# A change to a kernel

A Trainium2 kernel in Tile for eight cores. Each change is traced through the code before it is run; then its result is given, and at the end why.

## The inputs

From the reference program:

~~~python
D_MODEL = 2048
BATCH = 1
SEQ = 256
DEPTH = 1
CHUNK = 64
CONV_WIDTH = 1024
CONV_K = 3
HG_HEADS = 8
HG_DK = 128
HG_DV = 128
HG_WIDTH = HG_HEADS * HG_DK
HG_CHUNK = 16
ATT_HEADS = 8
ATT_DH = 128
ATT_WIDTH = ATT_HEADS * ATT_DH
ATT_LEFT_CHUNKS = 8
BAND = ATT_LEFT_CHUNKS + 1
MAX_REL_DIST = 256
D_FF = 4 * D_MODEL
PLE_DIM = 256
N_BRANCH = 3
EPS = 1e-6
LB_FLOOR = 1e-30
MASK_VALUE = -1e30
IN_COLS = 3 * CONV_WIDTH + 4 * HG_WIDTH + 3 * ATT_WIDTH + N_BRANCH * D_MODEL
kernel_name = "hybrid_gated_conv_hgrn2_chunkattn_encoder"
_drawn_inputs = setup_float32
def setup_float32(seed: int = 0) -> dict:
    key = jax.random.key(0)
    ks = jax.random.split(key, 20)
    f32 = jnp.float32
    def nrm(k, shape, scale):
        return jax.random.normal(k, shape, f32) * scale
    return {
        "x": nrm(ks[0], (BATCH, SEQ, D_MODEL), 1.0),
        "p": nrm(ks[1], (DEPTH, BATCH, SEQ, PLE_DIM), 1.0),
        "w_in": nrm(ks[2], (DEPTH, D_MODEL, IN_COLS), D_MODEL ** -0.5),
        "conv_w": nrm(ks[3], (DEPTH, CONV_K, CONV_WIDTH), CONV_K ** -0.5),
        "hg_lb_logits": nrm(ks[4], (DEPTH, HG_WIDTH), 0.5),
        "hg_norm_g": 1.0 + nrm(ks[5], (DEPTH, HG_DV), 0.02),
        "att_rel_bias": nrm(ks[6], (DEPTH, ATT_HEADS, 2 * MAX_REL_DIST + 1), 0.2),
        "w_branch": nrm(ks[7], (DEPTH, N_BRANCH, CONV_WIDTH, D_MODEL), CONV_WIDTH ** -0.5),
        "w_o": nrm(ks[8], (DEPTH, D_MODEL, D_MODEL), D_MODEL ** -0.5),
        "w_ff1": nrm(ks[9], (DEPTH, D_MODEL, D_FF), D_MODEL ** -0.5),
        "w_ff2": nrm(ks[10], (DEPTH, D_FF, D_MODEL), D_FF ** -0.5),
        "w_ple_in": nrm(ks[11], (DEPTH, PLE_DIM, D_MODEL), PLE_DIM ** -0.5),
        "w_ple_gate": nrm(ks[12], (DEPTH, D_MODEL, D_MODEL), D_MODEL ** -0.5),
        "g_mix": 1.0 + nrm(ks[13], (DEPTH, D_MODEL), 0.02),
        "g_ff": 1.0 + nrm(ks[14], (DEPTH, D_MODEL), 0.02),
        "g_ple": 1.0 + nrm(ks[15], (DEPTH, D_MODEL), 0.02),
        "g_final": 1.0 + nrm(ks[16], (D_MODEL,), 0.02),
    }
def setup_float32(seed=0):
    import zlib
    import numpy as np
    out = dict(_drawn_inputs(seed))
    spreads = {}
    factors = {'hg_norm_g': 8.0, 'att_rel_bias': 4.234, 'g_ff': 3.489, 'g_ple': 8.0, 'g_final': 2.904}
    for name, (base, spread) in spreads.items():
        noise = np.random.default_rng([zlib.crc32(name.encode()), seed]).standard_normal(out[name].shape)
        drawn = base * np.exp(spread * noise) if base else spread * noise
        out[name] = __import__('jax').numpy.asarray(drawn.astype(out[name].dtype))
    for name, factor in factors.items():
        out[name] = (out[name] * factor).astype(out[name].dtype)
    return out
def setup_inputs():
    return {k: jnp.asarray(v).astype(jnp.bfloat16) for k, v in setup_float32(0).items()}
~~~

## The kernel

This version passes the check below.

~~~python
import ml_dtypes
import numpy as np
from concourse import bass, mybir
F32 = mybir.dt.float32
BF = mybir.dt.bfloat16
AF = mybir.ActivationFunctionType
OP = mybir.AluOpType
AX = mybir.AxisListType.X
GROUPS = [list(range(8))]
EPS = 1e-6
LOG_FLOOR = float(np.log(np.float32(1e-30)))
LN_SET = "natural_log_exp_and_others"
TANH_SET = "exp_and_others"
def input_shard_spec():
    c = ("core_a", "core_b", "hbm")
    return {
        "w_branch": (None, None, None, c),
        "w_o": (None, None, c),
        "w_ff1": (None, None, c),
        "w_ff2": (None, c, None),
        "w_ple_in": (None, None, c),
        "w_ple_gate": (None, None, c),
        "conv_w": (None, None, c),
        "att_rel_bias": (None, c, None),
        "g_ff": (None, c),
        "g_ple": (None, c),
        "g_final": (c,),
    }
def _consts():
    s = np.arange(128)[:, None]
    t = np.arange(128)[None, :]
    level = np.where(t > s, np.floor(np.log2(np.maximum(s ^ t, 1))), -1.0)
    level = np.where(s == t, 7.0, level)
    blocks = [(s == t), level, (s + t == 127)]
    return np.concatenate([x.astype(ml_dtypes.bfloat16) for x in blocks], axis=1)
def kernel(tc, ins, outs):
    nc = tc.nc
    out = outs[0]
    PE, V, S, P = nc.tensor, nc.vector, nc.scalar, nc.gpsimd
    w_in = ins["w_in"]
    ET = mybir.EngineType
    SPE, ACT, PEE, POOL, DVE = ET.SP, ET.Activation, ET.PE, ET.Pool, ET.DVE
    with (
        tc.sbuf_pool(name="keep", bufs=1) as kp,
        tc.sbuf_pool(name="wts", bufs=16) as wp,
        tc.sbuf_pool(name="tmp", bufs=2) as tp,
        tc.psum_pool(name="pmm", bufs=5) as pm,
        tc.psum_pool(name="paux", bufs=3) as pa,
    ):
        def keep(shape, dt, name, tag=None):
            return kp.tile(shape, dt, name=name, tag=tag or name)
        def mm_tile(shape, dt=F32):
            return pm.tile(shape, dt, name="mm", tag="mm")
        def aux_tile(shape, dt=F32):
            return pa.tile(shape, dt, name="aux", tag="aux")
        stream = []
        depth = [8.0]
        def sync_dep(a, b):
            tc.add_manual_dep(
                a.ins, b.ins.name, mybir.DependencyInfo(mybir.DependencyClass.Sync, mybir.DependencyReason.DATA),
                reason="order",
            )
        def wload(dst, src, after=None, cost=1.56):
            d = nc.sync.dma_start(out=dst, in_=src)
            if after is not None:
                sync_dep(d, after)
            queued = cost
            for e, c in reversed(stream):
                queued += c
                if queued > depth[0]:
                    sync_dep(d, e)
                    break
            stream.append((d, cost))
        def wtile(c):
            w = wp.tile([128, 2048], BF, name="w", tag="w")
            return w[:].rearrange("p (k c) -> p k c", c=c)
        def load_cols(src, after=None, c=256, parts=1):
            v = wtile(c)
            s3 = src.rearrange("(k p) c -> p k c", p=128)
            n = 2048 // c // parts
            for i in range(parts):
                wload(v[:, i * n:(i + 1) * n], s3[:, i * n:(i + 1) * n], after[i] if isinstance(after, list) else after, 1.56 / parts)
            return v
        yga = [keep([128, 8, 256], BF, f"yga{i}") for i in range(3)]
        rcv = keep([128, 8, 256], BF, "rcv")
        mga = [keep([128, 8, 256], BF, f"mga{t}") for t in range(2)]
        hga = [keep([128, 8, 256], BF, f"hga{t}") for t in range(2)]
        pga = yga[:2]
        h2ga = hga
        h3a = mga
        ssa = [keep([128, 8], F32, f"ssa{t}") for t in range(2)]
        ss2a = [keep([128, 8], F32, f"ss2a{t}") for t in range(2)]
        ss3a = [keep([128, 16], F32, f"ss3a{t}") for t in range(2)]
        shared1 = [x[:] for x in yga + [rcv] + mga + hga + ssa + ss2a + ss3a]
        cst_d = nc.inline_tensor(_consts(), name="consts")
        xt = keep([128, 2, 2048], BF, "xt", "rA")
        ident = keep([128, 128], BF, "ident")
        vecs = keep([24, 128], BF, "vecs")
        ones = keep([128, 128], BF, "ones")
        V.memset(ones[:], 1.0)
        eps = keep([128, 1], F32, "eps")
        V.memset(eps[:], EPS)
        nfl = keep([128, 1], F32, "nfl")
        V.memset(nfl[:], -LOG_FLOOR)
        one1 = keep([128, 1], F32, "one1")
        V.memset(one1[:], 1.0)
        ones_f = keep([128, 256], F32, "ones_f")
        V.memset(ones_f[:], 1.0)
        u = keep([128, 258], F32, "u")
        V.memset(u[:, 0:2], 0.0)
        cst = keep([128, 2, 128], BF, "cst")
        level, anti = cst[:, 0], cst[:, 1]
        mask = keep([128, 8, 128], BF, "mask")
        BT = keep([128, 256], BF, "BT")
        gfin = keep([128, 256], BF, "gfin")
        wpi = keep([128, 2, 256], BF, "wpi")
        pt_in = keep([128, 2, 256], BF, "pt_in")
        xo = keep([128, 2, 256], BF, "xo")
        W = {}
        with (
            tc.manual_schedule(engines={SPE, ACT, PEE, POOL, DVE}),
            tc.collective(replica_groups=GROUPS, shared_outs=shared1, sems=29) as cc,
        ):
            sems = list(cc.sems)
            def bcast(dst, src, acq, **kw):
                sem = sems.pop()
                inc = cc.remote_dma_broadcast_einops(dst, src, remote_sem=sem, **kw)
                cc.wait_inc(sem, inc, acquire=[acq])
            def gather(dst, src):
                bcast(dst, src, dst, repeat="R p f -> S p R f")
            def gather1(dst, src):
                bcast(dst.rearrange("p (r f) -> p r f", r=8), src, dst, repeat="R p f -> S p R f")
            S.preload_act_table_set(LN_SET)
            x3 = ins["x"][0, :, :].rearrange("(t p) c -> p t c", p=128)
            wload(xt[:, :, 0:1024], x3[:, :, 0:1024])
            nc.sync.dma_start(out=ident[:], in_=cst_d[:, 0:128])
            nc.sync.dma_start(out=vecs[0:16, :], in_=ins["g_mix"][0, :].rearrange("(k p) -> k p", p=128))
            pid = nc.sync.partition_id()
            def load_head(n, g):
                v = wtile(128)
                wload(v, w_in[0, :, bass.ds(pid * 128 + g * 1024, 128)].rearrange("(k p) c -> p k c", p=128), cost=2.9)
                W[n] = v
            def load_gate(b, after=None, hks=(0, 1)):
                base = 10240 + 2048 * b
                W.setdefault(("gate", b), [])
                for hk in hks:
                    v = wtile(256)
                    wload(v, w_in[0, hk * 1024:(hk + 1) * 1024, bass.ds(pid * 256 + base, 256)].rearrange("(k p) c -> p k c", p=128), after)
                    W["gate", b].append(v)
            gcol = (pid + 1 + (pid + 5) // 8) * 1024
            def load_grp(p, j):
                W["grp", p, j] = load_cols(w_in[0, j * 512:(j + 1) * 512, bass.ds(gcol + p * 512, 512)], c=512)
            load_grp(0, 0)
            wload(xt[:, :, 1024:2048], x3[:, :, 1024:2048])
            load_grp(0, 1)
            load_grp(0, 2)
            load_head("hf", 4)
            nc.sync.dma_start(out=cst[:], in_=cst_d[:, 128:384].rearrange("p (b t) -> p b t", b=2))
            for lo, src in ((16, ins["g_ff"][0, :]), (18, ins["g_ple"][0, :])):
                nc.sync.dma_start(out=vecs[lo:lo + 2, :], in_=src.rearrange("(k p) -> k p", p=128))
            nc.sync.dma_start(out=vecs[20:23, :], in_=ins["conv_w"][0, :, :])
            nc.sync.dma_start(out=vecs[23:24, :], in_=ins["hg_norm_g"][0, :].rearrange("(o p) -> o p", o=1))
            load_grp(0, 3)
            for j in range(4):
                load_grp(1, j)
            load_gate(2)
            rb_ap = ins["att_rel_bias"][0, 0, :]
            nc.sync.dma_start(out=BT[:], in_=bass.AP(tensor=rb_ap.tensor, offset=rb_ap.offset + 129, ap=[[1, 128], [1, 256]]))
            load_head("cb", 0)
            load_gate(1, None, (0,))
            warm = aux_tile([128, 128])
            for _ in range(30):
                PE.matmul(warm[:], ones[:], ones[:], start=True, stop=True)
            pv = aux_tile([128, 16], BF)
            PE.transpose(pv[:], vecs[0:16, :], ident[0:16, 0:16])
            gmf = keep([128, 16], F32, "gmf")
            V.tensor_copy(gmf[:], pv[:])
            xT = keep([128, 16, 256], BF, "xT", "rX")
            xN = keep([128, 16, 256], BF, "xN", "rX2")
            pss0 = [mm_tile([128, 256]) for _ in range(4)]
            def grp(p, j, pss):
                x_ = xN if p else xT
                kd = [(k, d) for k in range(j * 4, j * 4 + 4) for d in range(4)]
                for k, d in sorted(kd, key=lambda e: e[1]) if j == 3 else kd:
                    PE.matmul(pss[d][:], W["grp", p, j][:, k % 4, d * 128:(d + 1) * 128], x_[:, k, :], start=k == 0, stop=k == 15)
            def transposed(q, t, split):
                pt = aux_tile([128, 4, 128], BF)
                for k in range(4):
                    c = q * 4 + k
                    PE.transpose(pt[:, k, :], xt[:, t, c * 128:(c + 1) * 128], ident[:])
                tt = slice(t * 128, (t + 1) * 128)
                if split:
                    V.tensor_tensor(xT[:, q * 4:q * 4 + split, tt], pt[:, 0:split], gmf[:, q * 4:q * 4 + split].unsqueeze(2).to_broadcast([128, split, 128]), OP.mult)
                for k in range(split, 4):
                    S.activation(xT[:, q * 4 + k, tt], pt[:, k, :], AF.Copy, scale=gmf[:, q * 4 + k:q * 4 + k + 1])
            for q, t, split in ((0, 0, 4), (0, 1, 1), (1, 0, 4), (1, 1, 2)):
                transposed(q, t, split)
            grp(0, 0, pss0)
            for q, t, split in ((2, 0, 4), (2, 1, 1), (3, 0, 4), (3, 1, 2)):
                transposed(q, t, split)
            jj = keep([128, 2048], BF, "junk", "rB")
            dgs = []
            NA = 1024
            for t in range(2):
                ss = tp.tile([128, 2], F32, name="ss")
                V.scalar_tensor_tensor(out=jj[:, NA:], in0=xt[:, t, NA:], scalar=1.0, in1=xt[:, t, NA:], op0=OP.mult, op1=OP.mult, accum_out=ss[:, 1:2])
                V.tensor_scalar(out=ss[:, 1:2], in0=ss[:, 1:2], scalar1=1.0 / 2048, scalar2=EPS, op0=OP.mult, op1=OP.add)
                S.activation(jj[:, 0:NA], xt[:, t, 0:NA], AF.Square, accum_out=ss[:, 0:1])
                st = tp.tile([128, 1], F32, name="st")
                S.activation(st[:], ss[:, 0:1], AF.Ln, bias=ss[:, 1:2], scale=1.0 / 2048)
                r = tp.tile([128, 1], F32, name="r")
                S.activation(r[:], st[:], AF.Exp, scale=-0.5)
                dgs.append(r)
            for t in range(2):
                dg = keep([128, 128], F32, f"dgx{t}")
                V.tensor_scalar(out=dg[:], in0=ident[:], scalar1=dgs[t][:], scalar2=None, op0=OP.mult)
                dgs[t] = dg
            R = keep([128, 256], F32, "R")
            def proj_T(w):
                ps = mm_tile([128, 256])
                for k in range(16):
                    PE.matmul(ps[:], w[:, k, :], xN[:, k, :], start=k == 0, stop=k == 15)
                return ps
            gt = keep([128, 3, 2, 256], F32, "gt")
            def gate_mm(b, cb, ps=None, ks=range(16)):
                ps = ps or mm_tile([128, 256])
                for k in ks:
                    PE.matmul(ps[:], W["gate", b][k // 8][:, k % 8, cb * 128:(cb + 1) * 128], xN[:, k, :], start=k == 0, stop=k == 15)
                return ps
            vT = keep([128, 24], F32, "vT")
            gff, gple, cw = vT[:, 16:18], vT[:, 18:20], vT[:, 20:23]
            ngh = keep([128, 1], F32, "ngh")
            grp(0, 1, pss0)
            grp(0, 2, pss0)
            ps_zr, psR = aux_tile([128, 256]), aux_tile([128, 256])
            for k in range(16):
                if k == 6:
                    for t in range(2):
                        PE.matmul(psR[:, t * 128:(t + 1) * 128], ones_f[:, 0:128], dgs[t][:], start=True, stop=True)
                PE.matmul(ps_zr[:], W["hf"][:, k, :], xT[:, k, :], start=k == 0, stop=k == 15)
            V.tensor_copy(R[:], psR[:])
            for q in range(4):
                P.tensor_tensor(xN[:, q * 4:(q + 1) * 4], xT[:, q * 4:(q + 1) * 4], R[:].unsqueeze(1).to_broadcast([128, 4, 256]), OP.mult)
            ps_z = keep([128, 256], F32, "z")
            V.tensor_tensor(ps_z[:], ps_zr[:], R[:], OP.mult)
            pv2 = aux_tile([128, 24], BF)
            PE.transpose(pv2[:], vecs[:], ident[0:24, 0:24])
            V.tensor_copy(vT[:], pv2[:])
            for l in range(8):
                V.tensor_scalar(out=mask[:, l], in0=level, scalar1=float(l), scalar2=None, op0=OP.is_equal)
            grp(0, 3, pss0)
            az = keep([128, 256], F32, "az")
            ls = keep([128, 256], F32, "ls")
            lk = keep([128, 256], F32, "lk")
            kb = keep([128, 256], BF, "kb")
            Gc = keep([128, 256], F32, "Gc")
            S.activation(az[:], ps_z[:], AF.Abs)
            S.activation(az[:], az[:], AF.Exp, scale=-1.0)
            S.activation(az[:], az[:], AF.Ln, bias=one1[:])
            V.scalar_tensor_tensor(out=ls[:], in0=ps_z[:], scalar=0.0, in1=az[:], op0=OP.min, op1=OP.subtract)
            S.activation(az[:], ls[:], AF.Abs, bias=nfl[:])
            S.activation(az[:], az[:], AF.Exp, scale=-1.0)
            S.activation(az[:], az[:], AF.Ln, bias=one1[:])
            V.tensor_tensor(lk[:], ls[:], ps_z[:], OP.subtract)
            V.scalar_tensor_tensor(out=az[:], in0=ls[:], scalar=LOG_FLOOR, in1=az[:], op0=OP.max, op1=OP.add)
            S.activation(kb[:], lk[:], AF.Exp)
            V.tensor_tensor_scan(Gc[:], ones_f[:], az[:], 0.0, OP.mult, OP.add)
            V.tensor_scalar(out=ngh[:], in0=vT[:, 23:24], scalar1=0.5, scalar2=None, op0=OP.mult)
            snd0 = keep([128, 8, 256], BF, "snd0", "rB")
            for d in range(4):
                V.tensor_tensor(snd0[:, d, :], pss0[d][:], R[:], OP.mult)
            D = keep([128, 8, 256], F32, "D", "rD")
            EX = keep([128, 2, 8, 256], BF, "EX", "rA")
            E, X = EX[:, 0], EX[:, 1]
            def half(a, b, side):
                return a.rearrange("p (n two b) -> p n two b", two=2, b=b)[:, :, side, :]
            for l in range(8):
                b = 1 << l
                edge = half(Gc[:], b, 0)[:, :, b - 1:b].to_broadcast([128, 128 // b, b])
                V.tensor_tensor(half(D[:, l, :], b, 0), edge, half(Gc[:], b, 0), OP.subtract)
                V.tensor_tensor(half(D[:, l, :], b, 1), half(Gc[:], b, 1), edge, OP.subtract)
            def x_side(side, m):
                for l in range(8):
                    b = 1 << l
                    V.tensor_tensor(half(X[:, l, :], b, side), half(E[:, l, :], b, side), half(m, b, side), OP.mult)
            pss1 = [mm_tile([128, 256])] + [aux_tile([128, 256]) for _ in range(3)]
            for j in range(4):
                grp(1, j, pss1)
            S.activation(E[:, 0:4], D[:, 0:4], AF.Exp)
            for d in range(4):
                if d % 2:
                    ev = V.tensor_copy(snd0[:, 4 + d, :], pss1[d][:])
                else:
                    S.copy(snd0[:, 4 + d, :], pss1[d][:])
            S.activation(E[:, 4:8], D[:, 4:8], AF.Exp)
            S.preload_act_table_set(TANH_SET)
            x_side(0, kb[:])
            mark = ev
            load_gate(1, mark, (1,))
            depth[0] = 3.95
            load_gate(0)
            for b in (2, 0, 1):
                W["br", b] = load_cols(ins["w_branch"][0, b, :, :])
            W["o"] = [load_cols(ins["w_o"][0, 0:1024, :])]
            bcast(rcv[:], snd0[:].rearrange("p r t -> p (r t)"), rcv[:], rearrange="R p (S f) -> S p R f")
            r_cc, r_ch, qb, r_hi, r_hg, r_aq, r_ak, r_av = [rcv[:, i, :] for i in range(8)]
            def do_gate(b, cb):
                ps = gate_mm(b, cb)
                S.activation(gt[:, b, cb, :], ps[:], AF.Tanh, scale=0.5)
            def gate_fin(b, cb):
                V.tensor_scalar(out=gt[:, b, cb], in0=gt[:, b, cb], scalar1=0.5, scalar2=0.5, op0=OP.mult, op1=OP.add)
            do_gate(2, 0)
            do_gate(2, 1)
            gate_fin(2, 0)
            V.memset(BT[0:64, 0:64], -1e30)
            qT = keep([128, 256], BF, "qT")
            V.tensor_scalar(out=qT[:], in0=r_aq, scalar1=128.0 ** -0.5, scalar2=None, op0=OP.mult)
            x_side(1, qb)
            pvt = aux_tile([128, 4, 128], BF)
            for n, src in enumerate((r_hi, r_av)):
                for t in range(2):
                    PE.transpose(pvt[:, n * 2 + t, :], src[:, t * 128:(t + 1) * 128], ident[:])
            vv = keep([128, 4, 128], BF, "vv")
            v, v2 = vv[:, 0:2], vv[:, 2:4]
            thg = keep([128, 256], F32, "thg")
            S.activation(thg[:], r_hg, AF.Tanh, scale=0.5)
            sums = keep([128, 2], F32, "sums")
            pss_l, nms = [], []
            for t in range(2):
                n = 128 * (t + 1)
                pss = aux_tile([128, n])
                PE.matmul(pss[:], qT[:, t * 128:(t + 1) * 128], r_ak[:, 0:n], start=True, stop=False)
                if t == 1:
                    PE.matmul(pss[:, 0:128], BT[:, 128:256], anti, start=False, stop=False)
                PE.matmul(pss[:, n - 128:n], BT[:, 0:128], anti, start=False, stop=True)
                nm = tp.tile([128, 1], F32, name="nm")
                V.tensor_reduce(out=nm[:], in_=pss[:], axis=AX, op=OP.max, negate=True)
                pss_l.append(pss)
                nms.append(nm)
            pes = []
            for t in range(2):
                n = 128 * (t + 1)
                pe = tp.tile([128, 256], F32, name="pexp")
                S.activation(pe[:, 0:n], pss_l[t][:], AF.Exp, bias=nms[t][:], accum_out=sums[:, t:t + 1])
                pes.append(pe)
            S.copy(vv[:], pvt[:])
            As = []
            AM = keep([128, 2, 8, 128], BF, "AM", "rB")
            for t in range(2):
                Am = AM[:, t]
                for q4 in range(2):
                    psA = mm_tile([128, 4, 128])
                    for j in range(4):
                        l = q4 * 4 + j
                        if l < 7:
                            xx = X[:, l, t * 128:(t + 1) * 128]
                            PE.matmul(psA[:, j, :], xx, xx, start=True, stop=True)
                        else:
                            PE.matmul(psA[:, j, :], kb[:, t * 128:(t + 1) * 128], qb[:, t * 128:(t + 1) * 128], start=True, stop=True)
                    V.tensor_tensor(Am[:, q4 * 4:(q4 + 1) * 4, :], psA[:], mask[:, q4 * 4:(q4 + 1) * 4, :], OP.mult)
            psx = mm_tile([128, 128])
            PE.matmul(psx[:], X[:, 7, 0:128], X[:, 7, 128:256], start=True, stop=True)
            Ax = keep([128, 128], BF, "Ax")
            S.copy(Ax[:], psx[:])
            S.preload_act_table_set(LN_SET)
            ps_cb = proj_T(W["cb"])
            cbs = keep([128, 256], F32, "ccs")
            S.copy(cbs[:], ps_cb[:])
            Pn = []
            for t in range(2):
                n = 128 * (t + 1)
                ri = tp.tile([128, 1], F32, name="ri")
                V.reciprocal(ri[:], sums[:, t:t + 1])
                pn = keep([128, n], BF, f"pn{t}")
                V.tensor_scalar(out=pn[:], in0=pes[t][:, 0:n], scalar1=ri[:], scalar2=None, op0=OP.mult)
                Pn.append(pn)
            V.tensor_tensor(AM[:, :, 0:4], AM[:, :, 0:4], AM[:, :, 4:8], OP.add)
            V.tensor_tensor(AM[:, :, 0:2], AM[:, :, 0:2], AM[:, :, 2:4], OP.add)
            As = keep([128, 2, 128], BF, "As")
            V.tensor_tensor(As[:], AM[:, :, 0], AM[:, :, 1], OP.add)
            V.scalar_tensor_tensor(out=thg[:], in0=thg[:], scalar=1.0, in1=r_hg, op0=OP.add, op1=OP.mult)
            ps_g10 = gate_mm(1, 0)
            ppt = aux_tile([128, 3, 128], BF)
            PE.transpose(ppt[:, 0, :], Pn[0][:], ident[:])
            PE.transpose(ppt[:, 1, :], Pn[1][:, 0:128], ident[:])
            PE.transpose(ppt[:, 2, :], Pn[1][:, 128:256], ident[:])
            PT = keep([128, 3, 128], BF, "PT")
            S.copy(PT[:], ppt[:])
            V.tensor_tensor(u[:, 2:258], r_cc, r_ch, OP.mult)
            cv = keep([128, 256], F32, "cv")
            V.tensor_scalar(out=cv[:], in0=u[:, 0:256], scalar1=cw[:, 0:1], scalar2=None, op0=OP.mult)
            V.scalar_tensor_tensor(out=cv[:], in0=u[:, 1:257], scalar=cw[:, 1:2], in1=cv[:], op0=OP.mult, op1=OP.add)
            V.scalar_tensor_tensor(out=cv[:], in0=u[:, 2:258], scalar=cw[:, 2:3], in1=cv[:], op0=OP.mult, op1=OP.add)
            ycv = keep([128, 256], BF, "ycv")
            V.tensor_tensor(ycv[:], cv[:], cbs[:], OP.mult)
            pso = aux_tile([128, 256])
            PE.matmul(pso[:, 0:128], v[:, 0, :], As[:, 0], start=True, stop=True)
            PE.matmul(pso[:, 128:256], v[:, 1, :], As[:, 1], start=True, stop=False)
            PE.matmul(pso[:, 128:256], v[:, 0, :], Ax[:], start=False, stop=True)
            osq = keep([128, 256], BF, "osq")
            S.activation(osq[:], pso[:], AF.Square)
            oc = keep([128, 256], F32, "oc")
            V.scalar_tensor_tensor(out=oc[:], in0=pso[:], scalar=ngh[:], in1=thg[:], op0=OP.mult, op1=OP.mult)
            ps_g11 = gate_mm(1, 1, ks=range(4))
            psy = aux_tile([128, 256])
            PE.matmul(psy[:, 0:128], v2[:, 0, :], PT[:, 0, :], start=True, stop=True)
            PE.matmul(psy[:, 128:256], v2[:, 0, :], PT[:, 1, :], start=True, stop=False)
            PE.matmul(psy[:, 128:256], v2[:, 1, :], PT[:, 2, :], start=False, stop=True)
            yatt = keep([128, 256], BF, "yatt")
            mark = S.copy(yatt[:], psy[:])
            def load_f1(q, after=None):
                for kh in range(2):
                    W["f1", q, kh] = load_cols(ins["w_ff1"][0, kh * 1024:(kh + 1) * 1024, q * 256:(q + 1) * 256], after[kh * 2:kh * 2 + 2] if after else None, parts=2)
            W["o"].append(load_cols(ins["w_o"][0, 1024:2048, :], mark))
            nc.sync.dma_start(out=xo[:], in_=ins["x"][0, :, bass.ds(pid * 256, 256)].rearrange("(t p) c -> p t c", p=128))
            gather(yga[2][:], yatt[:])
            gather(yga[0][:], ycv[:])
            psn = aux_tile([128, 256])
            PE.matmul(psn[:], ones, osq[:], start=True, stop=True)
            rs = keep([128, 256], F32, "rs")
            S.activation(rs[:], psn[:], AF.Ln, bias=eps[:], scale=1.0 / 128)
            S.activation(rs[:], rs[:], AF.Exp, scale=-0.5)
            S.preload_act_table_set(TANH_SET)
            yhg = keep([128, 256], BF, "yhg")
            mark = V.tensor_tensor(yhg[:], oc[:], rs[:], OP.mult)
            gather(yga[1][:], yhg[:])
            S.activation(gt[:, 1, 0, :], ps_g10[:], AF.Tanh, scale=0.5)
            gate_mm(1, 1, ps_g11, range(4, 16))
            S.activation(gt[:, 1, 1, :], ps_g11[:], AF.Tanh, scale=0.5)
            gate_fin(2, 1)
            gate_fin(1, 0)
            gate_fin(1, 1)
            do_gate(0, 0)
            do_gate(0, 1)
            gate_fin(0, 0)
            gate_fin(0, 1)
            mts = keep([128, 2, 2, 256], F32, "mts", "rB")
            mt = [mts[:, 0], mts[:, 1]]
            marks = []
            def branch(b, cb, tt, n):
                ps = mm_tile([128, n])
                for k in range(8):
                    PE.matmul(ps[:], W["br", b][:, k, cb * 128:(cb + 1) * 128], yga[b][:, k, tt], start=k == 0, stop=k == 7)
                return ps
            for cb in range(2):
                ps = branch(2, cb, slice(0, 256), 256)
                V.tensor_tensor(mt[0][:, cb], gt[:, 2, cb], ps[:], OP.mult)
            for t in range(2):
                tt = slice(t * 128, (t + 1) * 128)
                m = keep([128, 2, 128], BF, f"mg{t}")
                for cb in range(2):
                    ps = branch(0, cb, tt, 128)
                    V.tensor_tensor(mt[1][:, cb, tt], gt[:, 0, cb, tt], ps[:], OP.mult)
                    V.tensor_tensor(mt[1][:, cb, tt], mt[1][:, cb, tt], mt[0][:, cb, tt], OP.add)
                for cb in range(2):
                    ps = branch(1, cb, tt, 128)
                    tb = tp.tile([128, 128], F32, name="tb")
                    V.tensor_tensor(tb[:], gt[:, 1, cb, tt], ps[:], OP.mult)
                    marks.append(V.tensor_tensor(m[:, cb, :], tb[:], mt[1][:, cb, tt], OP.add))
                    gather(mga[t][:, :, cb * 128:(cb + 1) * 128], m[:, cb, :])
            h1T = []
            sqs = []
            for t in range(2):
                h1 = keep([128, 2, 128], F32, f"h1T{t}")
                hp = keep([128, 256], BF, f"hp{t}")
                sq = keep([128, 2, 128], BF, f"sq{t}")
                for cb in range(2):
                    ps = mm_tile([128, 128])
                    PE.matmul(ps[:], xo[:, t, cb * 128:(cb + 1) * 128], ident[:], start=True, stop=False)
                    for n in range(16):
                        k = (n % 8) * 2 + n // 8
                        PE.matmul(ps[:], W["o"][k // 8][:, k % 8, cb * 128:(cb + 1) * 128], mga[t][:, k // 2, (k % 2) * 128:(k % 2 + 1) * 128], start=False, stop=n == 15)
                    marks.append(V.tensor_scalar(out=hp[:, cb * 128:(cb + 1) * 128], in0=ps[:], scalar1=gff[:, cb:cb + 1], scalar2=None, op0=OP.mult))
                    gather(hga[t][:, :, cb * 128:(cb + 1) * 128], hp[:, cb * 128:(cb + 1) * 128])
                    S.copy(h1[:, cb], ps[:])
                    S.activation(sq[:, cb], ps[:], AF.Square)
                h1T.append(h1)
                sqs.append(sq)
            h1s = []
            for t in range(2):
                hs = keep([128, 2, 2, 128], BF, f"h1s{t}")
                V.tensor_copy(hs[:, 0], h1T[t][:])
                V.tensor_tensor(hs[:, 1], h1T[t][:], hs[:, 0], OP.subtract)
                h1s.append(hs)
            def sumsq(sq, dst, name):
                pss = aux_tile([128, 1])
                for cb in range(2):
                    PE.matmul(pss[:], sq[:, cb, :], ones[:, 0:1], start=cb == 0, stop=cb == 1)
                ssl = keep([128, 1], F32, name)
                V.tensor_copy(ssl[:], pss[:])
                gather1(dst, ssl[:])
            load_f1(0, [mark, None, marks[1], marks[3]])
            load_f1(1, [marks[6], marks[7], marks[7], marks[7]])
            load_f1(2, [marks[7]] * 4)
            load_f1(3)
            nc.sync.dma_start(out=wpi[:], in_=ins["w_ple_in"][0, :, :].rearrange("(k p) c -> p k c", p=128))
            nc.sync.dma_start(out=pt_in[:], in_=ins["p"][0, 0, :, :].rearrange("(t p) c -> p t c", p=128))
            nc.sync.dma_start(out=gfin[:], in_=ins["g_final"][:].rearrange("(o c) -> o c", o=1).to_broadcast([128, 256]))
            depth[0] = 4.7
            for d in range(8):
                W["f2", d] = load_cols(ins["w_ff2"][0, :, d * 256:(d + 1) * 256])
            W["pg"] = [load_cols(ins["w_ple_gate"][0, i * 1024:(i + 1) * 1024, :], parts=2) for i in range(2)]
            sumsq(sqs[0], ssa[0][:], "ssl0")
            rl = keep([128, 4, 2, 128], F32, "rl", "rB")
            ots = keep([128, 2, 2048], BF, "ot", "rD")
            acts = [keep([128, 4, 256], BF, f"act{t}") for t in range(2)]
            def ff1(t, q):
                ps = mm_tile([128, 2, 128])
                for f in range(2):
                    for n in range(16):
                        k = n if q else (n % 8) * 2 + n // 8
                        PE.matmul(ps[:, f, :], W["f1", q, k // 8][:, k % 8, f * 128:(f + 1) * 128], hga[t][:, k // 2, (k % 2) * 128:(k % 2 + 1) * 128], start=n == 0, stop=n == 15)
                r_ = rl[:, (t * 4 + q) % 4]
                S.activation(r_, ps[:], AF.Relu)
                V.tensor_tensor(acts[t][:, q, :], r_.rearrange("p f t -> p (f t)"), ps[:].rearrange("p f t -> p (f t)"), OP.mult)
            R2b = []
            dgr = {}
            def r2_pre(t):
                sst = tp.tile([128, 1], F32, name="sst")
                V.tensor_reduce(out=sst[:], in_=ssa[t][:], axis=AX, op=OP.add)
                V.tensor_scalar(out=sst[:], in0=sst[:], scalar1=1.0 / 2048, scalar2=EPS, op0=OP.mult, op1=OP.add)
                V.reciprocal(sst[:], sst[:])
                dgr[t] = keep([128, 128], F32, f"dgr{t}", ("thg", "hgc")[t])
                V.tensor_scalar(out=dgr[t][:], in0=ident[:], scalar1=sst[:], scalar2=None, op0=OP.mult)
            def r2_mm(t):
                psR = aux_tile([128, 128])
                PE.matmul(psR[:], ones_f[:, 0:128], dgr[t][:], start=True, stop=True)
                R2 = keep([128, 128], F32, f"R2{t}")
                V.tensor_copy(R2[:], psR[:])
                R2b.append(R2)
            h2b, sq2, h2p = {}, {}, {}
            for t in range(2):
                h2b[t] = keep([128, 2, 128], BF, f"h2b{t}")
                sq2[t] = keep([128, 2, 128], BF, f"sq2{t}")
                h2p[t] = keep([128, 2, 128], BF, f"h2p{t}")
            snd = [keep([128, 8, 256], BF, f"snd{t + 1}", f"rS{t}") for t in range(2)]
            def ff2(t, cbs, between=()):
                between = list(between)
                step = 2 // len(cbs)
                for d0 in range(0, 8, step):
                    ps = mm_tile([128, 256])
                    todo = [(d, cb) for d in range(d0, d0 + step) for cb in cbs]
                    for j, (d, cb) in enumerate(todo):
                        for k in range(8):
                            PE.matmul(ps[:, j * 128:(j + 1) * 128], W["f2", d][:, k, cb * 128:(cb + 1) * 128], acts[t][:, k // 2, (k % 2) * 128:(k % 2 + 1) * 128], start=k == 0, stop=k == 7)
                    if step == 1:
                        dst = snd[t][:, d0, :].rearrange("p (d t) -> p d t", d=2)
                    else:
                        dst = snd[t][:, d0:d0 + 2, cbs[0] * 128:(cbs[0] + 1) * 128]
                    V.tensor_tensor(dst, ps[:].rearrange("p (d t) -> p d t", d=2), R2b[t][:].unsqueeze(1).to_broadcast([128, 2, 128]), OP.mult)
                    for g in between.pop(0) if between else ():
                        next(g)
                lo, n = cbs[0] * 128, 128 * len(cbs)
                bcast(pga[t][:, :, lo:lo + n], snd[t][:, :, lo:lo + n], pga[t][:, :, lo:lo + n], rearrange="R p S f -> S p R f")
            def ff2_sum(t, cbs):
                lo, n = cbs[0] * 128, 128 * len(cbs)
                sl = slice(cbs[0], cbs[0] + len(cbs))
                ps = mm_tile([128, len(cbs), 128])
                flat = ps[:].rearrange("p c t -> p (c t)")
                for i in range(2):
                    PE.matmul(flat, ident[:], h1s[t][:, i, sl].rearrange("p c t -> p (c t)"), start=i == 0, stop=False)
                for r in range(8):
                    PE.matmul(flat, ident[:], pga[t][:, r, lo:lo + n], start=False, stop=r == 7)
                for j, cb in enumerate(cbs):
                    V.tensor_scalar(out=h2p[t][:, cb, :], in0=ps[:, j], scalar1=gple[:, cb:cb + 1], scalar2=None, op0=OP.mult)
                gather(h2ga[t][:, :, lo:lo + n], h2p[t][:, sl, :].rearrange("p c t -> p (c t)"))
                S.activation(sq2[t][:, sl], ps[:], AF.Square)
                S.copy(h2b[t][:, sl], ps[:])
            def ff2_add(t, cb):
                lo = cb * 128
                h2 = keep([128, 128], F32, f"h2s{t}{cb}")
                for c in (0, 64):
                    V.tensor_reduce(out=h2[:, c:c + 64], in_=pga[t][:, :, lo + c:lo + c + 64].rearrange("p r c -> p c r"), axis=AX, op=OP.add)
                    yield
                V.tensor_tensor(h2[:], h2[:], h1T[t][:, cb, :], OP.add)
                V.tensor_scalar(out=h2p[t][:, cb, :], in0=h2[:], scalar1=gple[:, cb:cb + 1], scalar2=None, op0=OP.mult)
                gather(h2ga[t][:, :, lo:lo + 128], h2p[t][:, cb, :])
                S.activation(sq2[t][:, cb], h2[:], AF.Square)
                S.copy(h2b[t][:, cb], h2[:])
                yield
            h2n, h2g, plg, psgs, hr = {}, {}, {}, {}, {}
            def h2_back(t):
                sumsq(sq2[t], ss2a[t][:], f"ssl2{t}")
                psh = aux_tile([128, 256])
                for cb in range(2):
                    PE.matmul(psh[:, cb * 128:(cb + 1) * 128], h2b[t][:, cb, :], ident[:], start=True, stop=True)
                h2n[t] = keep([128, 256], F32, f"h2n{t}", ("thg", "hgc")[t])
                h2g[t] = keep([128, 256], F32, f"h2g{t}", ("lk", "Gc")[t])
                V.tensor_tensor(h2n[t][:], psh[:], pls[t][:], OP.add)
            def ple_pre(t):
                V.tensor_tensor(h2g[t][:], h2n[t][:], gfin[:], OP.mult)
            pls = []
            pT = keep([128, 2, 256], BF, "pT")
            def ple_in1():
                ptp = aux_tile([128, 2, 2, 128], BF)
                for kk in range(2):
                    for t in range(2):
                        PE.transpose(ptp[:, kk, t, :], pt_in[:, t, kk * 128:(kk + 1) * 128], ident[:])
                S.copy(pT[:], ptp[:].rearrange("p k t c -> p k (t c)"))
            def ple_in2():
                for t in range(2):
                    psp = aux_tile([128, 256])
                    for kk in range(2):
                        PE.matmul(psp[:], pT[:, kk, t * 128:(t + 1) * 128], wpi[:, kk, :], start=kk == 0, stop=kk == 1)
                    pl = keep([128, 256], F32, f"pls{t}", ("ccs", "cv")[t])
                    S.mul(pl[:], psp[:], 0.5)
                    pls.append(pl)
                    plg[t] = keep([128, 256], F32, f"plg{t}", ("az", "ls")[t])
                    V.tensor_tensor(plg[t][:], pl[:], gfin[:], OP.mult)
            neg_half = keep([128, 1], F32, "neg_half")
            V.memset(neg_half[:], -0.5)
            eps8 = {}
            for sc, n in ((1.0, 16), (4.0, 8)):
                eps8[sc] = keep([128, n], F32, f"eps{n}")
                V.memset(eps8[sc][:], EPS * sc / n)
            def rnorm(src, name, scale=1.0):
                s_ = keep([128, 1], F32, name)
                n = 8 if scale == 4.0 else 16
                jn = keep([128, n], F32, name + "j")
                V.scalar_tensor_tensor(out=jn[:], in0=src, scalar=scale / 2048, in1=eps8[scale][:], op0=OP.mult, op1=OP.add, accum_out=s_[:])
                r_ = keep([128, 1], F32, name + "r")
                P.tensor_tensor(r_[:], s_[:], neg_half[:], OP.pow)
                return r_
            def ple_mm(t, cbs, hs=None):
                if t not in psgs:
                    psgs[t] = mm_tile([128, 256]) if hs is None else [mm_tile([128, 128]) for _ in range(2)]
                for h in [None] if hs is None else hs:
                    for cb in cbs:
                        for r in range(8):
                            k = r * 2 + cb
                            o, w = (psgs[t][:], W["pg"][k // 8][:, k % 8, :]) if hs is None else (psgs[t][h][:], W["pg"][k // 8][:, k % 8, h * 128:(h + 1) * 128])
                            PE.matmul(o, h2ga[t][:, r, cb * 128:(cb + 1) * 128], w, start=cb == 0 and r == 0, stop=cb == 1 and r == 7)
            def ple_hr(t):
                hr[t] = rnorm(ss2a[t][:], f"s2{t}", 4.0)
            def ple_post(t, parts):
                w = 256 // parts
                ssl3 = keep([128, 2], F32, f"ssl3{t}")
                if parts == 1:
                    V.memset(ssl3[:, 1:2], 0.0)
                h3p = keep([128, 256], BF, f"h3p{t}")
                th, ta, h3 = [tp.tile([128, 256], F32, name=n) for n in ("th", "ta", "h3")]
                for i in range(parts):
                    S.activation(th[:, i * w:(i + 1) * w], psgs[t][:] if parts == 1 else psgs[t][i][:], AF.Tanh, scale=hr[t][:])
                yield
                for i in range(parts):
                    c = slice(i * w, (i + 1) * w)
                    V.tensor_tensor(ta[:, c], th[:, c], plg[t][:, c], OP.mult)
                    if t == 0:
                        yield
                    else:
                        V.tensor_tensor(h3[:, c], th[:, c], pls[t][:, c], OP.mult)
                    V.tensor_tensor(h3p[:, c], ta[:, c], h2g[t][:, c], OP.add)
                    gather(h3a[t][:, :, c], h3p[:, c])
                    if t == 0:
                        V.tensor_tensor(h3[:, c], th[:, c], pls[t][:, c], OP.mult)
                        yield
                    V.tensor_tensor(h3[:, c], h3[:, c], h2n[t][:, c], OP.add)
                    yield
                    S.activation(th[:, c], h3[:, c], AF.Square, accum_out=ssl3[:, i:i + 1])
                gather1(ss3a[t][:], ssl3[:])
                yield
            def final_scale(t, s3, lo, hi, e=V):
                h3f = h3a[t][:].rearrange("p r f -> p (r f)")
                if e is V:
                    V.tensor_scalar(out=ots[:, t, lo:hi], in0=h3f[:, lo:hi], scalar1=s3[:], scalar2=None, op0=OP.mult)
                else:
                    S.activation(ots[:, t, lo:hi], h3f[:, lo:hi], AF.Copy, scale=s3[:])
            def store(t, lo, hi, q):
                q.dma_start(out=out[0, t * 128:(t + 1) * 128, lo:hi], in_=ots[:, t, lo:hi])
            ff1(0, 0)
            sumsq(sqs[1], ssa[1][:], "ssl1")
            ff1(1, 0)
            ff1(0, 1)
            r2_pre(0)
            ff1(1, 1)
            r2_mm(0)
            ff1(0, 2)
            r2_pre(1)
            ff1(1, 2)
            r2_mm(1)
            ff1(0, 3)
            ple_in1()
            ff1(1, 3)
            ple_in2()
            ff2(0, (0, 1))
            add0, add1 = ff2_add(0, 0), ff2_add(0, 1)
            ff2(1, (0,), [(), (), (add0,), (add0, add0)])
            ff2(1, (1,), [(add1,), (add1,), (add1,)])
            h2_back(0)
            ff2_sum(1, (0,))
            ple_hr(0)
            ple_pre(0)
            ple_mm(0, (0, 1))
            post0, post1 = ple_post(0, 1), ple_post(1, 2)
            ff2_sum(1, (1,))
            next(post0)
            next(post0)
            next(post0)
            h2_back(1)
            next(post0)
            ple_hr(1)
            ple_pre(1)
            ple_mm(1, (0,), (0, 1))
            ple_mm(1, (1,), (0, 1))
            next(post0)
            next(post1)
            next(post1)
            next(post1)
            s30 = rnorm(ss3a[0][:], "s30")
            next(post1)
            for lo in (0, 512):
                final_scale(0, s30, lo, lo + 512)
                store(0, lo, lo + 512, nc.sync)
            final_scale(0, s30, 1536, 2048, S)
            store(0, 1536, 2048, S)
            s31 = rnorm(ss3a[1][:], "s31")
            final_scale(0, s30, 1024, 1536)
            store(0, 1024, 1536, nc.sync)
            final_scale(1, s31, 0, 512)
            store(1, 0, 512, nc.sync)
            final_scale(1, s31, 1600, 2048, S)
            store(1, 1600, 2048, S)
            final_scale(1, s31, 512, 1600)
            store(1, 512, 1600, nc.sync)
~~~

## The check

Each version is built for the chip and then run in the instruction-level simulator with its race detector on. The run must end, and the outputs must be finite and agree with the reference within bounds. A version can fail by a data race, a semaphore race, a deadlock, NaN or inf, wrong values, a read of memory that it has not written, or a refusal by the build. The simulator fills memory that was never written with NaN and refuses most reads of bytes that still belong to an earlier tile. Tile gives a tile its slot at its first write; tiles of one tag take their slots in the order in which the code first writes them, while other ready work may be reordered; a deadlock over slots is found when the kernel is built.

## Change 1, to the kernel above

~~~diff
--- before.py
+++ after.py
@@ -685,21 +685,23 @@
             ff2(0, (0, 1))
             add0, add1 = ff2_add(0, 0), ff2_add(0, 1)
             ff2(1, (0,), [(), (), (add0,), (add0, add0)])
-            ff2(1, (1,), [(add1,), (add1,), (add1,)])
+            ff2(1, (1,), [(add1,), (add1,)])
+            next(add1)
+            ff2_sum(1, (0,))
             h2_back(0)
-            ff2_sum(1, (0,))
+            ple_mm(0, (0,))
+            ple_pre(0)
+            ff2_sum(1, (1,))
             ple_hr(0)
-            ple_pre(0)
-            ple_mm(0, (0, 1))
+            ple_mm(0, (1,))
             post0, post1 = ple_post(0, 1), ple_post(1, 2)
-            ff2_sum(1, (1,))
+            h2_back(1)
             next(post0)
             next(post0)
+            ple_hr(1)
             next(post0)
-            h2_back(1)
+            ple_pre(1)
             next(post0)
-            ple_hr(1)
-            ple_pre(1)
             ple_mm(1, (0,), (0, 1))
             ple_mm(1, (1,), (0, 1))
             next(post0)
~~~

### Trace

1. The diff in order.
 - Hunk a: `ff2(1, (1,), ...)` drops its third `(add1,)`. `next(add1)` now follows the call, so it comes after the `bcast` of `snd[1]` cb 1 into `pga[1]`.
 - Hunk b: `ff2_sum(1, (0,))` moves ahead of `h2_back(0)`. It touches one "mm" bank, `h2p[1]`, `h2ga[1]`, `sq2[1]`, `h2b[1]`.
 - Hunk c: `ple_mm(0, (0, 1))` is split into `(0,)` and `(1,)`, with `ple_pre(0)`, `ff2_sum(1, (1,))` and `ple_hr(0)` between.
 - Hunk d: `h2_back(1)` moves before the first `next(post0)`; `ple_hr(1)` and `ple_pre(1)` move between the steps of `post0`.

2. Generator counts. `ff2_add` yields after the c=0 reduce, after the c=64 reduce, and at its end. For `add1`, `ff2(1, (1,))` has step 2 and four trips, d0 = 0, 2, 4, 6. Trips 0 and 2 pop one entry each, and trips 4 and 6 pop nothing. The separate `next(add1)` is the third and runs the add, `h2p[0][:, 1]`, the gather, the Square and the copy. No body is lost. `post0` with parts=1 yields after tanh, after `ta`, after the gather and `h3` product, after the `h3` add, and after `gather1`. The new text has four `next(post0)` before `ple_mm(1, ...)` and one after: five.

3. Does `h2_back(0)` read `sq2[0]` and `h2b[0]` before they are written? cb 0 comes from `add0` inside `ff2(1, (0,))`. cb 1 comes from `S.activation(sq2[t][:, cb], h2[:], AF.Square)` and `S.copy` in the third `next(add1)`, still earlier in the text. Both halves are written first.

4. Split accumulation, `ple_mm(0, (0,))`. `psgs[0]` is made with `mm_tile([128, 256])`; the first matmul (cb=0, r=0) has start true, and r=7 has stop false. The second call finds `t in psgs`, keeps the tile, and runs cb=1, r=0..7 with start false and stop only at r=7. k runs 0, 2, ..., 14 and then 1, 3, ..., 15, all sixteen blocks. Could `ff2_sum(1, (1,))`, with its own `start=i == 0`, clear the written bits of the open group? The Trainium skill's PSUM page limits a first-matmul clear to the 2 KiB bank of its output. That output is another live "mm" tile, and PSUM tiles are padded to a bank. The group survives and adds correctly.

5. "mm" slots, five. Order of first writes: four `ff2(1, (1,))` tiles, `ff2_sum(1, (0,))`, `psgs[0]`, `ff2_sum(1, (1,))`, then the two `psgs[1]` tiles. Each ff2 tile is freed by its V product, which has no later dependence. `psgs[0]` takes the slot of the first ff2 tile; the next sum takes the second. `psgs[0]` is freed by the tanh in `post0`, but nothing up to `psgs[1]` needs its slot. "aux" order is pss, psh for t=0 and then for t=1, each freed by a V op that follows. No slot cycle.

6. Can in-order queues block across cores? PE at `ff2_sum(1, (0,))` needs `pga[1]` cb 0, broadcast at the end of `ff2(1, (0,))`. PE at `ple_mm(0, (1,))` needs `h2ga[0]` cb 1, sent by the third `next(add1)`. V at `ple_hr(1)` needs `ss2a[1]`, whose `gather1` is in `h2_back(1)`, before `next(post0)`. Every wait follows its send in the text, and all cores share that text, so no cycle forms.

7. Semaphores: each `bcast` pops its own, and the number of calls is unchanged. The new pop order is the same on every core. No two broadcasts share a count.

8. Alias `h2ga = hga`: can a peer's earlier `gather(h2ga[1] ...)` overwrite `hga[1]` while this core's `ff1(1, q)` reads it? The peer sends after its matmuls read `pga[1]` from all eight ranks. This core's share leaves after the ff2 products on `acts[1]`, which read all of its q blocks and so follow `ff1(1, 3)`. So the chain of sends closes it. For `h2ga[0]` cb 1, `add1` reads `pga[0]`, sent after `acts[0]` is complete.

9. Names and shared tags. `h2g[0]` in tag "lk" is written by `ple_pre(0)` from `h2n[0]` of `h2_back(0)`, then read by the third `next(post0)`. `h2n[1]` in "hgc" follows `dgr[1]`, last read in `r2_mm(1)`. `h2g[1]` in "Gc" replaces `Gc`, long consumed. `hr[0]` exists before tanh, and `hr[1]` before `next(post1)`. "th", "ta" and "h3" keep their order, `post0` then `post1`.

10. Weighing: no operand, dtype or shape changes, and no fault was found. The riskiest new access is the matmul group left open in `psgs[0]` across `ff2_sum(1, (1,))`; the separate bank from `mm_tile` and `start=cb == 0 and r == 0` close it. The forecast is a pass.

Verdict before the run: it passes the check (chance of passing: 91 in 100).

### Result

The version passed the check.

## Why change 1 passed

A near version read memory that it had not written, or went out of bounds:

~~~text
concourse.bass_interp.WorkerFailure: Worker process crashed during simulation: 1 (exit code 1), 3 (exit code 1), 4 (exit code 1), 5 (exit code 1), 6 (exit code 1), 8 (exit code 1)
Worker 1 raised RuntimeError: Attempt to read data for sbuf tensor ss3a0_121 (id: 18) accessed memory that's uninitialized
(The other workers' errors are in this exception's `raised`, and on stderr.)
~~~

From that version to this one:

~~~diff
--- before.py
+++ after.py
@@ -702,4 +702,5 @@
             next(post0)
             ple_pre(1)
+            next(post0)
             ple_mm(1, (0,), (0, 1))
             ple_mm(1, (1,), (0, 1))
~~~

What breaks most easily here is the interleaving of `post0`, a generator whose remaining body is silently dropped if it is resumed too few times. For t=0 with parts=1, `ple_post` yields five times: after the tanh, after `ta`, after the `h3p` gather and `h3` product, after the `h3` add, and after `gather1(ss3a[t][:], ssl3[:])`. The fifth resume therefore runs the Square and sends the sums. This version has four `next(post0)` before `ple_mm(1, (0,), (0, 1))` and one after the second `ple_mm`, so `gather1` is issued before `rnorm(ss3a[0][:], "s30")`.

The near version lacks only the `next(post0)` after `ple_pre(1)`. With four resumes it stops after the `h3` add. Nothing sends or announces `ss3a[0]`, and `rnorm` reads unwritten SBUF: the message names `ss3a0_121`. The yields give this rule in the code, and the message confirms it. A `cc.wait_inc` that is never reached declares no count, so no wait could have protected the read.

The open `psgs[0]` group is safe too: `ff2_sum(1, (1,))` starts in another live tile's bank, and the Trainium skill's PSUM page limits the clear to the output's own bank.

The trace in hindsight. The forecast was right. Step 2 decided it: its count of five resumes of `post0`, four before `ple_mm(1, ...)` and one after, is exactly what the near version misses, and the three resumes of `add1` also recount correctly. Step 2 did not name the consequence of a missing resume, an unsent `ss3a[0]`, though it counted the yield after `gather1`. The pass agrees with steps 5 to 8: no slot cycle, no cross-core stall and no alias overwrite was reported. It settles nothing about a chip. No step rested on left-out lines.

To carry over. When a change rearranges `next()` calls on generators that emit kernel instructions, count resumes against yields for each argument case, and check that the resume that sends a buffer is reached before that buffer's first read.
